# A change to a kernel

A Trainium2 kernel in raw Bass. Each change is traced through the code before it is run; then its result is given, and at the end why.

## The inputs

From the reference program:

~~~python
D_MODEL = 1024
BATCH = 1
SEQ = 512
DEPTH = 2
GRID_W = 64
CTX_LEN = 256
N_EVEN = (DEPTH + 1) // 2
N_ODD = DEPTH // 2
RNN_WIDTH = D_MODEL // 2
LRU_HEADS = 8
LRU_HEAD_DIM = RNN_WIDTH // LRU_HEADS
LRU_CONV = 4
LRU_C = 8.0
LRU_A_MIN = 0.9
LRU_A_MAX = 0.999
HYENA_WIDTH = D_MODEL // 2
HYENA_ORDER = 2
HYENA_SHORT_CONV = 3
FILTER_EMB = 33
FILTER_HIDDEN = 64
HYENA_DECAY_TARGET = 1e-2
HYENA_FAST_PCT = 0.3
HYENA_SLOW_PCT = 1.5
HYENA_SHIFT = 0.05
IN_WIDTH = 2 * RNN_WIDTH + (HYENA_ORDER + 1) * HYENA_WIDTH
CONF_KERNEL = 31
N_EXPERTS = 16
EC_CAPACITY = 2
EXPERT_FF = 1024
N_MOD = 6
EPS = 1e-6
DEPTH_2 = 1
N_MIXERS = 4
MIX_WIDTH = 256
HEAD_DIM = 64
N_HEADS = 4
NORM_EPS = 1e-6
NEG_INF = -1e30
GDN_CONV = 4
GDN_CHUNK = 64
SG_CHUNK = 128
SG_GROUPS = 4
SG_GROUP_DIM = MIX_WIDTH // SG_GROUPS
RWKV_DECAY_RANK = 64
RWKV_A_RANK = 64
RWKV_GN_EPS = 64e-5
RW_WIDTH = 3 * MIX_WIDTH + RWKV_DECAY_RANK + RWKV_A_RANK
NSA_KV_DIM = HEAD_DIM
NSA_CMP_LEN = 32
NSA_SEL_BLOCK = 64
def setup_inputs(seed=0):
    out = dict(first_inputs(seed))
    for name, value in second_inputs(seed + 1).items():
        if name != "x":
            out[name + "_2"] = value
    return out
def setup_inputs(seed=0):
    import zlib
    import numpy as np
    out = dict(_drawn_inputs(seed))
    spreads = {}
    factors = {'conv_a_b': 2.772,
     'lru_br': 51.932,
     'lru_bi': 27.395,
     'conv_b_b': 6.671,
     'filt_freq': 2.904,
     'cf_b1': 8.0,
     'cf_dw_b': 7.293,
     'cf_ln_b': 8.0,
     'cf_b2': 8.0,
     'sg_ln_gain_2': 4.685,
     'sg_ln_bias_2': 32.819,
     'sg_b_s_2': 3.004,
     'rw_w_up_2': 3.293,
     'rw_a0_2': 5.545,
     'rw_k_k_2': 136.26,
     'rw_k_a_2': 3.283,
     'rw_gn_bias_2': 8.0,
     'nsa_cmp_pos_2': 4.99,
     'gdn_norm_2': 2.736,
     'rw_gn_gain_2': 2.978}
    for name, (base, spread) in spreads.items():
        noise = np.random.default_rng([zlib.crc32(name.encode()), seed]).standard_normal(out[name].shape)
        drawn = base * np.exp(spread * noise) if base else spread * noise
        out[name] = jnp.asarray(drawn.astype(out[name].dtype))
    for name, factor in factors.items():
        out[name] = (out[name] * factor).astype(out[name].dtype)
    return out
~~~

## The kernel

This version passes the check below. Parts that the changes do not touch are left out, as marked.

~~~python
import itertools
import math
import numpy as np
import concourse.bass as bass
from concourse import mybir
F32 = mybir.dt.float32
ALU = mybir.AluOpType
ACT = mybir.ActivationFunctionType
AXX = mybir.AxisListType.X
P = 128
T = 512
D = 1024
KD = D // P
NT = T // P
TC = 256
NE = 16
NPAIR = NE // 2
CAP = 2 * T // NE
FF = 1024
# ... lines 20 to 22 left out
CH = 64
# ... lines 24 to 28 left out
NMOD = 6
FEMB, FHID = 33, 64
# ... lines 31 to 37 stand in the diff
LEVELS = 6
HALVES = [slice(0, 64), slice(64, 128)]
QKV, GZ, SU, SV, SZ, RK, RZ, NQ, NKV, NZ, NPROJ = 0, 6, 8, 10, 12, 14, 21, 23, 25, 28, 30
# ... lines 41 to 49 left out
VOFF, _n = {}, 0
for _name, _w in VEC:
# ... lines 52 to 67 stand in the diff
    def put(name, a):
        c[:a.shape[0], COFF[name]:COFF[name] + a.shape[1]] = a
    t64 = np.arange(64)[None, :]
    put("ident", np.eye(P))
    put("ones", np.ones((P, P)))
    put("blk1", (p // 64 == np.arange(P)[None, :] // 64) * 1.0)
    put("i64", (p % 64 == t64) * 1.0)
    put("strict", (p % 64 < t64) * 1.0)
    put("incl", (p % 64 <= t64) * 1.0)
    put("level", np.concatenate([((t64 // b) % 2 == 1) * ((p % 64) // b == t64 // b - 1) * 1.0
                                 for b in (1 << i for i in range(LEVELS))], 1))
    put("reset", np.tile((np.arange(T) % CH != 0)[None, :] * 1.0, (P, 1)))
# ... lines 80 to 82 left out
    put("sela", sel.reshape(4, 256))
    c[32:36, COFF["selb"]:COFF["selb"] + 256] = sel.reshape(4, 256)
    put("iota", np.tile(np.arange(P)[None, :] % 64 + 1, (P, 1)))
# ... lines 86 to 91 stand in the diff
    cd, cm = np.zeros((P, 4, 32)), np.zeros((P, 4, 32))
    for q in range(4):
        d = (128 * q + p) - (16 * np.arange(32)[None, :] + 31)
        cm[:, q] = (d >= 0) & (np.arange(32)[None, :] < NCMP)
        cd[:, q] = np.where(cm[:, q] > 0, d, BIG)
    put("cdist", cd.reshape(P, -1))
    put("cseen", cm[:, :, 0])
    put("tril", (p <= np.arange(P)[None, :]) * 1.0)
    put("sign", (-1.0) ** np.arange(P)[None, :])
    put("signs", (-1.0) ** p)
    put("strip", (p == 32 * np.arange(4)[None, :]) * 1.0)
    put("strip16", (p == 32 * np.arange(4)[None, :] + 16) * 1.0)
    put("eps16", np.where(p % 32 < 16, EPS, EPS * EPS))
# ... lines 105 to 110 left out
def dft_constants():
# ... lines 112 to 128 left out
    w = (2.0 * math.pi / T) * np.arange(T)[:, None]
# ... lines 130 to 136 left out
class Kernel:
    def __init__(self, nc, a, known):
        self.nc, self.a, self.known, self.counted = nc, a, known, {}
# ... lines 140 to 162 stand in the diff
            self.count[name] = 0
        return self.sems[name]
    def up(self, sem, name=None, step=1):
        s = self.sem(sem)
        self.count[sem] += step
        if name is not None:
            assert name not in self.counted, name
            self.counted[name] = (sem, self.count[sem])
        return s, step
    def at(self, name):
        sem, value = self.known[name] if self.known else ("vector", 1)
        return self.sem(sem), value
    def vec(self, ins, name=None):
        ins.then_inc(*self.up("vector", name))
        self.nc.vector.wait_ge(self.sems["vector"], self.count["vector"])
    def act(self, ins, name=None):
# ... lines 179 to 182 left out
    def mm(self, out, lhsT, rhs, start=True, stop=True):
        return self.nc.tensor.matmul(out, lhsT, rhs, start=start, stop=stop, skip_group_check=True)
    def turn(self, out, in_, n=P):
        return self.nc.tensor.transpose(out, in_, self.con("ident", 0, n, 0, n))
# ... lines 187 to 190 left out
        self.counted[name] = (sem, self.count[sem])
    def vector_of(self, name, i=0, n=1, parts=P):
# ... lines 193 to 200 stand in the diff
    def __init__(self, nc, at):
        self.nc, self.next = nc, at
    def sb(self, name, shape):
        t = self.nc.alloc_sbuf_tensor_at(name, shape, F32, offset=self.next)
        self.next += -(-4 * math.prod(shape[1:]) // 32) * 32
        assert self.next <= self.nc.sbuf_usable_end, name
        return t
    def then(self):
        return Place(self.nc, self.next)
# ... lines 210 to 236 left out
        ins = k.mm(k.bank[b][32 * g:32 * g + 32, 0:P], k.con("ones", 0, 32), src[:, g * P:(g + 1) * P], c == 0, c == kd - 1)
# ... lines 238 to 258 left out
def spread_tensor(k, name, b, i=0):
    t = k.nc.tensor
    t.wait_ge(*k.at(f"{name}.strips"))
    k.mm(k.bank[b][:, :], k.con("ones"), k.RS[i][:, :]).then_inc(*k.up("tensor", f"{name}.spread"))
# ... lines 263 to 266 left out
        k.vec(v.scalar_tensor_tensor(out=dst(c), in0=src(c), scalar=k.GA[:, slot, c:c + 1], in1=k.bank[b][:, :],
                                     op0=ALU.mult, op1=ALU.mult), f"{name}.scaled{c}")
def rms_tensor(k, name, kd, n, b=7):
    for c in range(kd):
        k.nc.tensor.wait_ge(*k.at(f"{name}.sq{c}"))
        k.mm(k.bank[b][:, 0:n], k.con("ones"), k.SQ[:, c % 2, 0:n], c == 0, c == kd - 1).then_inc(
# ... lines 273 to 281 left out
def gain_vector(k, slot, norm, off, layer, scale_chunk, r=0):
# ... lines 283 to 287 left out
def project_steps(k, name, sources, free=(None, None)):
    p = k.nc.sync
    for i, src in enumerate(sources):
        last = f"{name}.mm{i - 2}" if i >= 2 else free[i]
        if last:
            p.wait_ge(*k.at(last))
# ... lines 294 to 383 left out
def pair_vector(k, f, name, i, gate, last, between=None):
# ... lines 385 to 416 left out
def dwconv_vector(k, dst, src, n, wname, w0, stride, ntap, lead, bname=None, b0=0, name=None):
    v, last = k.nc.vector, [j for j in range(ntap) if j != lead][-1]
# ... lines 419 to 443 left out
        k.vec(v.scalar_tensor_tensor(out=tmp3, in0=tmp3, scalar=1.0 / d, in1=tmp2, op0=ALU.add, op1=ALU.mult))
    k.vec(v.scalar_tensor_tensor(out=tmp, in0=tmp3, scalar=1.0, in1=tmp, op0=ALU.add, op1=ALU.mult))
    k.vec(v.tensor_scalar(x, x, 0.0, None, ALU.max))
    k.vec(v.scalar_tensor_tensor(out=x, in0=tmp, scalar=2.0, in1=x, op0=ALU.mult, op1=ALU.add), f"{name}.softplus")
# ... lines 448 to 452 left out
ROWS = [(layer, n) for layer in range(2) for n in range(24)]
NEARLY = 4 * KD
def adaln_sync(k, wm, lo, hi, free=()):
    p, slots = k.nc.sync, wm.shape[1]
    for n in range(lo, hi):
        layer, j = ROWS[n]
        if n - slots >= lo:
            p.wait_ge(*k.at(f"ad.row{n - slots}"))
# ... lines 461 to 463 left out
        p.dma_start(wm[:, (n - lo) % slots, :], src).then_inc(*k.up(f"wm{lo}_{(n - lo) % slots}", f"ad.w{n}", 16))
        yield
def adaln_tensor(k, wm, cs, lo, hi, rows):
    t, slots = k.nc.tensor, wm.shape[1]
# ... lines 468 to 481 left out
def turned_tensor(k, g, rows):
    k.nc.tensor.wait_ge(*k.at("consts"))
    k.nc.tensor.wait_ge(*k.at(f"ad.rows{g}"))
    for j in range(4):
        ins = k.turn(k.bank[4 + g % 2][:, j * P:(j + 1) * P], rows[:, j * P:(j + 1) * P])
# ... lines 487 to 501 left out
def mods_vector(k, g):
    v, layer, i = k.nc.vector, g // 3, g % 3
# ... lines 504 to 526 left out
class Mixer:
    def __init__(self, k):
        at = Place(k.nc, k.base)
# ... lines 530 to 532 left out
        late = at.then()
        self.fw = late.sb("dft", [P, 2, 2 * T])
        self.inv = late.sb("idft", [P, 8, T // 2])
        self.pr = late.sb("proj", [P, 20, T])
        lru = late.then()
# ... lines 538 to 549 stand in the diff
        self.rc = top.sb("ctx_rms", [P, TC])
        self.ra = k.SQ[:, :, :].rearrange("p s (c t) -> p (s c) t", c=2)
        self.wm = k.X[:, :, :].rearrange("p (s c) t -> p s (c t)", s=2)
def filter_loads(k, m):
# ... lines 554 to 560 left out
    s.dma_start(k.C[:, 0:NFIRST], a["consts"][:, 0:NFIRST]).then_inc(*k.up("consts", "consts", 16))
# ... lines 562 to 567 left out
def filter_hidden_tensor(k, f, layer):
    t = k.nc.tensor
    t.wait_ge(*k.at(f"sp.w{layer + 1}"))
# ... lines 571 to 579 left out
def opening_tensor(k, m, f, first, second):
    t = k.nc.tensor
    t.wait_ge(*k.at("lru.clear"))
    zeros_tensor(k, m, 1)
    filter_hidden_tensor(k, f, 0)
    t.wait_ge(*k.at("cond"))
# ... lines 586 to 595 left out
    t.wait_ge(*k.at("consts"))
# ... lines 597 to 615 left out
def taps_tensor(k, f, o):
    t, bank = k.nc.tensor, k.bank
    for n in range(2):
# ... lines 619 to 625 left out
        cols = slice(n * P, (n + 1) * P)
# ... lines 627 to 634 left out
    t, bank = k.nc.tensor, k.bank
# ... lines 636 to 659 left out
    k.vec(v.scalar_tensor_tensor(out=dst, in0=q, scalar=-c1, in1=dst, op0=ALU.mult, op1=ALU.add))
    k.vec(v.scalar_tensor_tensor(out=dst, in0=q, scalar=-(2 * math.pi - c1), in1=dst, op0=ALU.mult, op1=ALU.add))
    k.vec(v.tensor_scalar(dst, dst, 3.1415925, -3.1415925, ALU.min, ALU.max), name)
def opening_vector(k, m, f):
    v, bank, SPL = k.nc.vector, k.bank, k.SPL
# ... lines 665 to 713 left out
    v, bank, q, parts = k.nc.vector, k.bank, f.q, f.parts
# ... lines 715 to 732 left out
    k.vec(k.nc.vector.scalar_tensor_tensor(out=dst, in0=src, scalar=k.GA[:, slot, c:c + 1], in1=r, op0=ALU.mult, op1=ALU.mult),
          f"{name}.scaled{c}")
def opening_scalar(k, m, f):
# ... lines 736 to 738 left out
    s.wait_ge(*k.at("cond.clear"))
# ... lines 740 to 748 left out
    s.wait_ge(*k.at("consts"))
# ... lines 750 to 785 left out
def block_sync(k, n):
    if n >= 2:
        k.nc.sync.wait_ge(*k.at(f"in{n - 2}.mm"))
    k.nc.sync.dma_start(k.W[:, n % 2, :, :], k.blocks("w_in", BLOCKS[n])).then_inc(*k.up(f"w{n % 2}", f"in{n}.w", 16))
def block_tensor(k, n, b, last=None):
    t = k.nc.tensor
    t.wait_ge(*k.at(f"in{n}.w"))
    if last:
        t.wait_ge(*k.at(last))
    for c in range(KD):
        ins = k.mm(k.bank[b][:, :], k.W[:, n % 2, c, :], k.H[:, c, :], c == 0, c == KD - 1)
# ... lines 797 to 803 left out
        ins = k.mm(k.bank[6][:, 0:TC], k.W[:, n % 2, c, :], m.xc[:, c, :], c == 0, c == KD - 1)
# ... lines 805 to 819 left out
    t, bank = k.nc.tensor, k.bank
# ... lines 821 to 833 left out
    s, bank = k.nc.scalar, k.bank
# ... lines 835 to 853 left out
    k.vec(v.scalar_tensor_tensor(out=s, in0=a, scalar=1.0, in1=s, op0=ALU.add, op1=ALU.mult))
    k.vec(v.scalar_tensor_tensor(out=h, in0=a, scalar=1.0, in1=h, op0=ALU.add, op1=ALU.mult))
# ... lines 856 to 873 left out
    t, bank = k.nc.tensor, k.bank
# ... lines 875 to 891 left out
    t, bank = k.nc.tensor, k.bank
# ... lines 893 to 903 left out
    v, bank, kf, sd = k.nc.vector, k.bank, m.kf, m.sd
# ... lines 905 to 917 left out
    t, bank = k.nc.tensor, k.bank
# ... lines 919 to 931 left out
    k.vec(v.scalar_tensor_tensor(out=front, in0=front, scalar=bias, in1=b[:, 0:TC], op0=ALU.mult, op1=ALU.add))
    k.vec(v.scalar_tensor_tensor(out=back, in0=back, scalar=bias, in1=b[:, 0:TC], op0=ALU.mult, op1=ALU.add))
# ... lines 934 to 936 left out
def out_weights(k, m, i):
    return k.W[:, i, :, :] if i < 2 else m.we[:, :, :]
def out_sync(k, m, experts):
# ... lines 940 to 946 stand in the diff
            for n in range(1, 4):
                unit_sync(k, experts, n)
        if i == 4:
            p.wait_ge(*k.at(f"hy1.back{KR - 1}"))
            p.wait_ge(*k.at(f"ya{KR - 1}"))
            unit_sync(k, experts, 4)
# ... lines 953 to 958 stand in the diff
    for c in range(4 * q, 4 * q + 4):
        ins = k.mm(k.bank[4 + i % 4][:, :], out_weights(k, m, i % 3)[:, c, :], m.pr[:, 4 + c, :], c == 0, c == KD - 1)
    return ins
def out_tensor(k, m, experts):
# ... lines 963 to 986 left out
        k.vec(v.scalar_tensor_tensor(out=k.X[:, i, :], in0=k.bank[4 + i % 4][:, :], scalar=k.MOD[:, 0, 16 + i, 0:1],
                                     in1=k.X[:, i, :], op0=ALU.mult, op1=ALU.add), f"wo.out{i}")
# ... lines 989 to 991 left out
def mixer0_sync(k, m, experts):
# ... lines 993 to 997 left out
    p.wait_ge(*k.at("lru.clear"))
    p.dma_start(m.gw[0:64, :, 0:64], a["lru_w"][0]).then_inc(*k.up("lru_w0", "lru.w0", 16))
    p.dma_start(m.gw[64:128, :, 64:128], a["lru_w"][1]).then_inc(*k.up("lru_w1", "lru.w1", 16))
# ... lines 1001 to 1006 left out
    rows = adaln_sync(k, m.wm, 2 * KD, NEARLY)
# ... lines 1008 to 1014 stand in the diff
            other_sync(k, m, u)
# ... lines 1016 to 1020 left out
    out_sync(k, m, experts)
def mixer0_tensor(k, m, experts):
    t = k.nc.tensor
    first = adaln_tensor(k, m.filters.wm, k.cs, 0, KD, k.mrow)
    second = adaln_tensor(k, m.filters.wm, k.cs, KD, 2 * KD, k.mrow)
    opening_tensor(k, m, m.filters, first, second)
    t.wait_ge(*k.at(f"mx.shifted{KD - 1}"))
    t.wait_ge(*k.at("lru.w0"))
    t.wait_ge(*k.at("lru.w1"))
# ... lines 1030 to 1057 left out
    t.wait_ge(*k.at("consts.more"))
    fence(k, "layer0", "tensor")
def mixer0_vector(k, m, experts):
# ... lines 1061 to 1101 left out
    v.wait_ge(*k.at("consts.more"))
# ... lines 1103 to 1106 left out
def mixer0_scalar(k, m):
# ... lines 1108 to 1122 left out
    s.wait_ge(*k.at("consts.more"))
    fence(k, "layer0", "scalar")
NEARLIER = (0, 1, 2, 3, 4, 7)
class Experts:
# ... lines 1127 to 1133 stand in the diff
        self.sl = at.sb("slots" + L, [P, NT, NE])
        work = k.W[:, 0, :, :].rearrange("p k c -> p (k c)")
        self.left = work[0:3 * NE, 0:T].rearrange("p (s t) -> p s t", s=2)
        self.best = work[0:3 * NE, 512:512 + CAP]
        self.late, self.both = work[0:NE, 576:576 + CAP], work[0:NE, 640:640 + CAP]
        self.bar, self.over = work[0:NE, 704:705], work[0:NE, 705:706]
# ... lines 1140 to 1142 left out
        self.pm = at.sb("pick" + L, [P, NT, 2, CAP])
        self.pt, self.tok = k.R, k.mrow
        self.place = k.nc.alloc_sbuf_tensor_at("place" + L, [P, 1], mybir.dt.uint32, offset=at.next)
        at.next += 32
# ... lines 1147 to 1166 stand in the diff
        self.order = sorted(up + down, key=lambda x: x[0])
        self.unit = {x: n for n, x in enumerate(self.order)}
        self.halved = (NRING, len(self.order) - 2, len(self.order) - 1)
    def used(self, n):
        i, q, e, j = self.order[n]
        return f"{self.name}.down{i}.{e}.{j}" if q == 2 else f"{self.name}.up{i}.{e}.{j}.{q}"
def router_sync(k, m):
    k.nc.sync.dma_start(m.rt[:, :, :], k.a["router"][m.layer].rearrange("p (k e) -> p k e", k=KD)).then_inc(
        *k.up("router", f"{m.name}.router", 16))
def unit_sync(k, m, n, h=None):
    i, q, e, j = m.order[n]
    dst = m.ring[n % NRING]
    if q == 2:
        src = k.a["exp_w2"][m.layer].rearrange("i f j p (k c) -> i f j p k c", k=4)[i, e, j]
    else:
        src = k.a[f"exp_w{q}"][m.layer].rearrange("e j p (k f) -> e j p k f", k=4)[2 * i + e, j]
    if h is None:
        k.nc.sync.dma_start(dst, src).then_inc(*k.up(f"ring{n % NRING}", f"{m.name}.w{n}", 16))
# ... lines 1185 to 1187 left out
def experts_sync(k, m, early):
    p, last = k.nc.sync, len(m.order)
    for n in range(last - 2):
        if n in early:
            continue
        if n in m.halved:
            for h in range(2):
# ... lines 1195 to 1201 stand in the diff
        for n in (last - 2, last - 1):
            if h == 0:
                p.wait_ge(*k.at(m.used(n - NRING)))
# ... lines 1205 to 1211 left out
def router_vector(k, m):
    v = k.nc.vector
    gain_vector(k, 2, "norm2_g", 8 * m.layer, m.layer, 32)
# ... lines 1215 to 1232 left out
        ins = k.mm(b[:, P:P + NE], k.con("ones"), m.sh[:, :], False, True)
    ins.then_inc(*k.up("tensor", f"{m.name}.n.sum{c}"))
def route_tensor(k, m):
    t, bank, name = k.nc.tensor, k.bank, m.name
# ... lines 1237 to 1243 left out
        ins = k.turn(bank[2][0:3 * NE, n * P:(n + 1) * P], flat[:, n * NE:(n + 3) * NE])
# ... lines 1245 to 1252 left out
    slots, mark = bank[1][:, 0:2 * NT * NE].rearrange("p (n q e) -> p n q e", n=NT, q=2), m.mark
# ... lines 1254 to 1256 left out
    k.mm(slots[:, :, 1, :], m.overs, k.con("ident", 0, NE, 0, NE).unsqueeze(1).broadcast_to([NE, NT, NE]), False, True).then_inc(
# ... lines 1258 to 1267 left out
def route_scalar(k, m):
    s, bank, name = k.nc.scalar, k.bank, m.name
# ... lines 1270 to 1274 left out
    for n in range(NT):
# ... lines 1276 to 1279 left out
        s.dma_start(k.a[f"rows{m.layer}"][n * P:(n + 1) * P, :], m.ht[:, n, :]).then_inc(*k.up(f"{name}.rows{n}", f"{name}.kept{n}", 16))
def route_vector(k, m):
    v, bank, name, SM = k.nc.vector, k.bank, m.name, k.SM
# ... lines 1283 to 1316 left out
    v.wait_ge(*k.at(f"{name}.slots"))
    slots = bank[1][:, 0:2 * NT * NE].rearrange("p (n q e) -> p n q e", n=NT, q=2)
    k.vec(v.tensor_tensor(m.mark[:, :, :, :], m.mark[:, :, :, :], slots, ALU.mult))
    k.vec(v.tensor_tensor(m.sl[:, :, :], m.mark[:, :, 0, :], m.mark[:, :, 1, :], ALU.add))
def tell_vector(k, m):
    v = k.nc.vector
# ... lines 1323 to 1329 stand in the diff
    iota = k.con("iota", 0, CAP).unsqueeze(1).unsqueeze(1).broadcast_to([P, NT, 2, CAP])
    so = m.sl[:, :, 2 * i:2 * i + 2].unsqueeze(3).broadcast_to([P, NT, 2, CAP])
    k.vec(k.nc.vector.tensor_tensor(picked(m, i)[:, :, :, :], iota, so, ALU.is_equal), f"{m.name}.pick{i}")
def places_tensor(k, m, i):
    t, b = k.nc.tensor, k.bank[7 if i else 5]
    t.wait_ge(*k.at(f"{m.name}.told" if i < 2 else f"{m.name}.pick{i}"))
    for n in range(NT):
        ins = k.mm(b[:, 0:NE + 1], picked(m, i)[:, n, :, :].rearrange("p e c -> p (e c)"), m.told[:, n, :], n == 0, n == NT - 1)
# ... lines 1338 to 1353 left out
def rows_pool(k, m):
# ... lines 1355 to 1357 left out
    for i in range(NPAIR - NFETCH, NPAIR):
# ... lines 1359 to 1361 left out
        g.indirect_dma_start(rows_of(m, i), None, k.a[f"rows{m.layer}"], bass.IndirectOffsetOnAxis(m.place[:, 0:1], 0)).then_inc(
# ... lines 1363 to 1365 left out
def gather_tensor(k, m, i, h):
    t, b = k.nc.tensor, k.bank[6 + h]
    t.wait_ge(*k.at(f"{m.name}.gate{i}" if i else f"{m.name}.pick0"))
# ... lines 1369 to 1398 left out
def up_tensor(k, m, i, e, between=None):
    t = k.nc.tensor
    for j in range(2):
        if e == 0 and i + j:
            t.wait_ge(*k.at(f"{m.name}.xs{i}.{j}"))
        for q, w in ((0, 1), (1, 3)):
# ... lines 1405 to 1414 left out
            ins.then_inc(*k.up("tensor", m.used(n)))
            if between and j == q == 0:
                between()
def up_scalar(k, m, i, e):
    k.nc.scalar.wait_ge(*k.at(m.used(m.unit[i, 3, e, 1])))
# ... lines 1420 to 1425 left out
    t, bank = k.nc.tensor, k.bank
    t.wait_ge(*k.at(f"{m.name}.hs{i}.{e}"))
    for c in range(4):
        ins = k.turn(bank[2 + e][:, c * P:(c + 1) * P], m.hs[:, e, c * P:(c + 1) * P])
# ... lines 1430 to 1435 left out
def scatter_tensor(k, m, i, chunks=range(KD)):
    t, back = k.nc.tensor, 4 if i == NPAIR - 1 else 2
    t.wait_ge(*k.at(f"{m.name}.pt{i}"))
    for c in chunks:
# ... lines 1440 to 1442 left out
        k.mm(scatter_bank(k, i, c)[:, :], m.yy[:, c * P:(c + 1) * P], m.pt[:, :]).then_inc(
# ... lines 1444 to 1448 left out
        k.vec(v.scalar_tensor_tensor(out=k.X[:, c, :], in0=scatter_bank(k, i, c)[:, :], scalar=k.MOD[:, m.layer, 40 + c, 0:1],
                                     in1=k.X[:, c, :], op0=ALU.mult, op1=ALU.add), f"{m.name}.add{i}.{c}")
def down_weights(m, n):
    return m.ring[n % NRING].rearrange("p k c -> p (k c)").rearrange("p (g c e t) -> p g c e t", g=2, c=4, e=2)
def down_tensor(k, m, i, f, j):
# ... lines 1454 to 1460 left out
    ins.then_inc(*k.up("tensor", m.used(n)))
# ... lines 1462 to 1481 left out
def experts_tensor(k, m, behind):
    t, bank = k.nc.tensor, k.bank
# ... lines 1484 to 1488 left out
    for i in range(NPAIR):
        more = i + 1 < NPAIR
# ... lines 1491 to 1575 left out
        at = Place(k.nc, k.base)
        self.wm = at.sb("cf_wmod", [P, 8, 2048])
        low, at = at.then(), Place(k.nc, k.base + 14 * 8192)
# ... lines 1579 to 1588 left out
def expand_sync(k, m):
    for i in range(KD):
        if i >= 2:
            k.nc.sync.wait_ge(*k.at(f"c1.d{i - 2}"))
        for e in range(2):
            k.nc.sync.dma_start(m.fast.w[i % 2][:, e, :, :], k.blocks("cf_w1", i + KD * (1 - e))).then_inc(
# ... lines 1595 to 1675 left out
        k.vec(v.scalar_tensor_tensor(out=u[:, :], in0=m.v[:, :] if i in SEVEN else b[:, :], scalar=bias, in1=gs[:, :],
                                     op0=ALU.add, op1=ALU.mult), f"c1.mult{i}")
# ... lines 1678 to 1685 left out
def mixer1_sync(k, m, experts):
# ... lines 1687 to 1690 left out
    blocks = pairs_sync(k, m.fast, "c2", [k.blocks("cf_w2", c) for c in range(KD)], (f"c1.d{KD - 2}", f"c1.d{KD - 1}"))
# ... lines 1692 to 1703 left out
    t, bank = k.nc.tensor, k.bank
# ... lines 1705 to 1760 left out
    v, bank = k.nc.vector, k.bank
# ... lines 1762 to 1792 left out
        at = Place(k.nc, k.base)
        self.pj = at.sb("proj2", [P, NPROJ, T])
        self.sl = at.sb("proj2_small", [96, T])
        self.ys = at.sb("mixer_out", [P, 8, T])
# ... lines 1797 to 1809 left out
        self.at, self.til, self.qt, self.aq, self.kh = (d.sb("delta_" + n, [P, 4, T]) for n in ("at", "til", "qt", "aq", "kh"))
# ... lines 1811 to 1813 left out
        self.z3, self.up = self.ys[:, 4, :], self.ys[:, 5, 0:256]
# ... lines 1815 to 1828 left out
        self.pt = n.sb("scores_t", [P, 2, 8 * P])
# ... lines 1830 to 1836 left out
def fast_sync(k, m):
    p = k.nc.sync
    for i in range(NPAIRS):
        if i >= 2:
            p.wait_ge(*k.at(f"w2.d{i - 2}"))
        for e in range(2):
            p.dma_start(m.fw[:, i % 2, e, :, :], k.blocks("w_in_2", 2 * i + e)).then_inc(
                *k.up(f"fw{i % 2}{e}", f"w2.w{i}.{e}", 16))
def fast_tensor(k, m):
    t, H = k.nc.tensor, k.H
# ... lines 1847 to 1903 left out
    v, H, ft, early = k.nc.vector, k.H, m.ft, early_vector(k, m)
# ... lines 1905 to 1943 left out
    k.vec(v.tensor_tensor_scan(t1, k.con("reset", p1=4), x, 0.0, ALU.mult, ALU.add))
# ... lines 1945 to 1956 left out
        k.vec(v.scalar_tensor_tensor(out=y, in0=lw, scalar=k.vector_of("rw_mu_2", c), in1=y, op0=ALU.mult, op1=ALU.add),
              f"rw.mixed{c}")
# ... lines 1959 to 1984 left out
ORDER = [NPROJ + 8 * q + m for m in range(KD) for q in range(4)]
# ... lines 1986 to 1988 left out
class Gates:
    def __init__(self, k, m):
        PJ = m.pj
# ... lines 1992 to 1998 left out
def gates_sync(k, g):
    p = k.nc.sync
    for j in range(FAST):
        p.wait_ge(*k.at(f"gates.mm{j - 2}" if j >= 2 else "small.mm"))
        p.dma_start(k.W[:, j % 2, :, :], k.blocks("w_in_2", ORDER[j])).then_inc(*k.up(f"w{j % 2}", f"gates.w{j}", 16))
    for i in range(NFAST):
        p.wait_ge(*k.at(f"gates.d{i - 2}" if i >= 2 else f"gates.mm{FAST - 1}" if i else "inverse.vector"))
        for e in range(2):
            p.dma_start(g.w[i % 2][:, e, :, :], k.blocks("w_in_2", ORDER[FAST + 2 * i + e])).then_inc(
                *k.up(f"gates_w{i % 2}{e}", f"gates.pw{i}.{e}", 16))
    p.wait_ge(*k.at(f"gates.d{NFAST - 2}"))
    for j in range(LATE, len(ORDER)):
        p.dma_start(g.block(k, j), k.blocks("w_in_2", ORDER[j])).then_inc(*k.up(f"gates_w0{j % 2}", f"gates.w{j}", 16))
# ... lines 2012 to 2021 left out
        ins = k.mm(b[:, :], w[:, c, :], k.H[:, c, :], c == 0, c == KD - 1)
# ... lines 2023 to 2027 left out
    t, H, a, b = k.nc.tensor, k.H, k.bank[3], k.bank[7]
# ... lines 2029 to 2151 left out
    v, H, t = k.nc.vector, k.H, g.t
# ... lines 2153 to 2174 left out
def head_sums_tensor(k, name, after, src, b):
    k.nc.tensor.wait_ge(*k.at(after))
    k.mm(k.bank[b][:, :], k.con("blk1"), src).then_inc(*k.up("tensor", name))
# ... lines 2178 to 2182 left out
        ins = k.mm(k.bank[b][32 * g:32 * g + 32, 0:P], m.heads[:, 32 * i:32 * i + 32], src[:, g * P:(g + 1) * P], i == 0, last)
# ... lines 2184 to 2200 left out
def head_square_scalar(k, name, after, dst, src, scale=1.0):
# ... lines 2202 to 2206 left out
    k.vec(v.scalar_tensor_tensor(out=x, in0=k.bank[b][:, :], scalar=-1.0 / HD, in1=x, op0=ALU.mult, op1=ALU.add),
          f"{name}.centred{i}")
# ... lines 2209 to 2211 left out
    k.vec(v.scalar_tensor_tensor(out=x, in0=x, scalar=gain, in1=k.bank[b][:, :], op0=ALU.mult, op1=ALU.mult), f"{name}.scaled{i}")
# ... lines 2213 to 2230 left out
def gdn_prepare_tensor(k, m, filler):
# ... lines 2232 to 2246 left out
    for p in range(2):
        q, key, val = PJ[:, p, :], PJ[:, 2 + p, :], PJ[:, 4 + p, :]
        t.wait_ge(*k.at("gp0.done" if p else "gp.scaled3"))
        k.mm(bank[0][:, :], k.con("sela", p * P, P, 0, 4), SL[0:4, :])
        k.mm(bank[1][:, :], k.con("selb", p * P, P, 32, 36), SL[32:36, :]).then_inc(*k.up("tensor", f"gp{p}.spread"))
# ... lines 2252 to 2288 left out
def gdn_prepare_vector(k, m):
# ... lines 2290 to 2303 left out
    for p in range(2):
        q, key, val = PJ[:, p, :], PJ[:, 2 + p, :], PJ[:, 4 + p, :]
# ... lines 2306 to 2363 left out
def rwkv_prepare_tensor(k, m):
# ... lines 2365 to 2371 left out
    for p in range(2):
        r, key, val = PJ[:, RK + p, :], PJ[:, RK + 2 + p, :], PJ[:, RK + 4 + p, :]
# ... lines 2374 to 2398 left out
def rwkv_prepare_scalar(k, m):
    s, bank, PJ = k.nc.scalar, k.bank, m.pj
    lw, L, aa, e = PJ[:, 12, :], PJ[:, 13, :], k.mrow[:, :], k.R[:, :]
# ... lines 2402 to 2426 left out
def rwkv_prepare_vector(k, m):
    v, bank, PJ = k.nc.vector, k.bank, m.pj
    lw, L, aa, kk, e = PJ[:, 12, :], PJ[:, 13, :], k.mrow[:, :], m.z3[:, :], k.R[:, :]
# ... lines 2430 to 2432 left out
    for p in range(2):
        r, key, val = PJ[:, RK + p, :], PJ[:, RK + 2 + p, :], PJ[:, RK + 4 + p, :]
# ... lines 2435 to 2523 left out
class Deltas:
    def __init__(self, k, m):
        PJ = m.pj
# ... lines 2527 to 2531 left out
def products_tensor(k, *products):
    last = {}
    for n in range(NCH):
        c = slice(n * CH, (n + 1) * CH)
        for name, b, left, right, halves, start in products:
            for r, o in zip(HALVES, halves):
                last[name] = k.mm(k.bank[b][o, c], left[r, c], right[r, c], start)
            if n == NCH - 1:
                last[name].then_inc(*k.up("tensor", name))
def below_pool(k, m, d, level, p):
    mask = k.con("level", level * CH, CH)
    k.pool(k.nc.gpsimd.tensor_tensor(fm3(d.lt[level % 2][:, p, :], NCH), fm3(m.at[:, p, :], NCH),
# ... lines 2544 to 2550 stand in the diff
    for p in range(4):
        below_pool(k, m, d, 1, p)
    for lv in range(2, LEVELS):
# ... lines 2554 to 2716 left out
def spatial_tensor(k, m, filler):
# ... lines 2718 to 2741 left out
    for c in range(2):
# ... lines 2743 to 2750 left out
        k.nc.tensor.matmul(bank[6][0:32, 0:32], one, one, start=True, stop=True).then_inc(*k.up("tensor", f"sp.mixed{c}"))
# ... lines 2752 to 2771 left out
def spatial_vector(k, m):
# ... lines 2773 to 2778 left out
    head_root_vector(k, m, "sp", m.rt[:, 0, :], m.ys[:, 0, :])
# ... lines 2780 to 2785 left out
    for c in range(2):
        y = m.ys[:, 2 + c, :]
        v.wait_ge(*k.at(f"sp.mixed{c}"))
        k.vec(v.tensor_tensor(y, PJ[:, SU + c, :], bank[4 + c][:, :], ALU.mult))
        k.vec(v.tensor_tensor(y, y, PJ[:, SZ + c, :], ALU.mult))
    fence(k, "spatial", "vector")
# ... lines 2792 to 2797 stand in the diff
    t.wait_ge(*k.at("ky.sigmoid"))
    for n in range(NT):
# ... lines 2800 to 2876 left out
def scores_tensor(k, m, n):
    t, bank = k.nc.tensor, k.bank
    c, hp, _ = UNITS[n]
    n1, n2, _ = blocks_of(m, c)
    q = m.pj[:, NQ + hp, c * P:(c + 1) * P]
    if n >= 2:
        t.wait_ge(*k.at(f"at{n - 1}.biased1.2"))
# ... lines 2884 to 2894 left out
def turned_weights_tensor(k, m, n):
    t, bank = k.nc.tensor, k.bank
    c, hp, u = UNITS[n]
# ... lines 2898 to 2907 stand in the diff
    blocks = blocks_of(m, c)[2]
# ... lines 2909 to 2917 stand in the diff
    scores_tensor(k, m, 0)
    scores_tensor(k, m, 1)
# ... lines 2920 to 2926 left out
    for n in range(1, last + 1):
        turned_weights_tensor(k, m, n)
        if n + 3 <= last:
            scores_tensor(k, m, n + 3)
        elif n + 2 == last:
            t.wait_ge(*k.at("mg.w0"))
            t.wait_ge(*k.at(f"at{last}.biased1.2"))
# ... lines 2934 to 2937 left out
def biased_vector(k, m, n):
    v, bank = k.nc.vector, k.bank
    c, hp, u = UNITS[n]
# ... lines 2941 to 2952 left out
def weights_vector(k, m, n):
    v = k.nc.vector
    c, hp, u = UNITS[n]
    tot = m.ms[:, u:u + 2, 3:6]
    v.wait_ge(*k.at(f"at{n}.exp"))
    k.vec(v.reciprocal(tot, tot))
    k.vec(v.tensor_tensor(tot, tot, m.gt[:, c, 6 * hp:6 * hp + 6].rearrange("p (h b) -> p h b", b=3), ALU.mult))
    for b, (lo, hi) in enumerate(spans_of(c)):
        if hi - lo <= P:
            x = m.sc[:, u:u + 2, lo:hi]
            k.vec(v.tensor_tensor(x, x, tot[:, :, b:b + 1].broadcast_to([P, 2, hi - lo]), ALU.mult),
                  f"at{n}.weights" if b == 2 else None)
        else:
            for e in range(2):
                x = m.sc[:, u + e, lo:hi]
                k.vec(v.tensor_scalar(x, x, m.ms[:, u + e, 3 + b:4 + b], None, ALU.mult))
def out_heads_vector(k, m, n):
    v = k.nc.vector
# ... lines 2971 to 2977 stand in the diff
    biased_vector(k, m, 1)
    weights_vector(k, m, 0)
# ... lines 2980 to 2989 stand in the diff
    c, hp, u = UNITS[n]
    for e in range(2):
# ... lines 2992 to 2996 left out
def turned_weights_scalar(k, m, n):
    s = k.nc.scalar
    c, hp, u = UNITS[n]
    j = len(blocks_of(m, c)[2]) - 1
    for e in range(2):
        bb, pt = (k.bank[4 + 2 * e], k.bank[5 + 2 * e]), m.pt[:, e, :]
# ... lines 3003 to 3018 left out
def merge_sync(k, m):
# ... lines 3020 to 3022 left out
    for c in range(KD):
        if c >= 2:
            p.wait_ge(*k.at(f"mg.y{c - 2}.3"))
        p.dma_start(m.wm[:, c % 2, :, :], k.blocks("w_branch", c)).then_inc(*k.up(f"merge_w{c % 2}", f"mg.w{c}", 16))
# ... lines 3027 to 3043 left out
def merge_vector(k, m):
    v = k.nc.vector
    for c in range(KD):
        row, sg = m.mix[:, c, :], m.sg[:, c % 2, :, :]
        v.wait_ge(*k.at(f"mg.g{c}"))
        for q in range(4):
# ... lines 3050 to 3053 left out
            else:
                k.vec(v.tensor_tensor(sg[:, q, :], sg[:, q, :], y, ALU.mult))
# ... lines 3056 to 3061 stand in the diff
    merge_sync(k, m)
    fence(k, "attended", "sync")
    last = f"gates.mm{len(ORDER) - 1}"
    all_steps(pairs_sync(k, m.fast, "w3", [k.blocks("w_out_2", i) for i in range(KD)], (last, last)))
def second_tensor(k, m):
    t, bank = k.nc.tensor, k.bank
    t.wait_ge(*k.at("ws.scaled"))
    for c in range(KD):
        if c == 4:
            spread_tensor(k, "n2", 5, 1)
# ... lines 3072 to 3077 stand in the diff
    spatial_tensor(k, m, filler)
    weave(filler, gdn_prepare_tensor(k, m, filler), rwkv_prepare_tensor(k, m))
# ... lines 3080 to 3164 left out
        k.vec(v.scalar_tensor_tensor(out=k.X[:, c, :], in0=k.X[:, c, :], scalar=k.vector_of("final_g", c), in1=bank[4][:, :],
                                     op0=ALU.mult, op1=ALU.mult))
# ... lines 3167 to 3172 stand in the diff
    spatial_vector(k, m)
    weave(None, gdn_prepare_vector(k, m), rwkv_prepare_vector(k, m))
# ... lines 3175 to 3197 left out
def build(nc, a, known):
    k = Kernel(nc, a, known)
    nc.sync.dma_start(k.V[:, :], a["vecs"]).then_inc(*k.up("vecs", "vecs", 16))
    mixer0, experts0, mixer1, experts1, second = Mixer(k), Experts(k, 0), Conformer(k), Experts(k, 1), Second(k)
# ... lines 3202 to 3215 left out
    mixer1_tensor(k, mixer1, experts1)
    def both_sums(c):
        two_sums_tensor(k, experts1, c)
    experts_tensor(k, experts1, both_sums)
    second_tensor(k, second)
    for m in (experts0, experts1):
# ... lines 3222 to 3226 left out
    experts_sync(k, experts0, NEARLIER)
    fence(k, experts0.name, "sync")
# ... lines 3229 to 3235 stand in the diff
    for c in range(KD):
        p.wait_ge(*k.at(f"n3.out{c}"))
# ... lines 3238 to 3248 left out
def arrange(inp):
# ... lines 3250 to 3285 left out
    cols = np.r_[0:768, 776:3592, 3604:7956]
# ... lines 3287 to 3298 left out
def program(make, shapes):
    known, nc = {}, None
    for _ in range(2):
# ... lines 3302 to 3304 left out
        for layer in range(2):
            a[f"rows{layer}"] = nc.dram_tensor(f"token_rows{layer}", (T, D), F32, kind="Internal").ap()
# ... lines 3307 to 3319 left out
~~~

## The check

Each version is built for the chip and then run in the instruction-level simulator with its race detector on. The run must end, and the outputs must be finite and agree with the reference within bounds. A version can fail by a data race, a semaphore race, a deadlock, NaN or inf, wrong values, a read of memory that it has not written, or a refusal by the build. The simulator fills memory that was never written with NaN and refuses most reads of bytes that still belong to an earlier tile.

## Change 1, to the kernel above

~~~diff
--- before.py
+++ after.py
@@ -31,7 +31,7 @@
 BIG = 1e30
 NCMP = T // 16 - 1
 SLOPES = [2.0 ** (-8.0 * (h + 1) / 4) for h in range(4)]
-NRING = 9
+NRING = 10
 NSEARCH = 8
 NFETCH = 3
 SCRATCH = 1024
@@ -52,16 +52,17 @@
     VOFF[_name] = _n
     _n += _w
 NVEC = _n
-CONST = [("ident", 128), ("ones", 128), ("sign", 128), ("signs", 1), ("blk1", 128), ("i64", 64), ("strict", 64), ("incl", 64),
-         ("level", LEVELS * 64), ("reset", 512), ("sela", 256), ("selb", 256),
-         ("iota", 128), ("dist", 512), ("distw", 384), ("cdist", 4 * 32), ("cseen", 4),
-         ("tril", 128), ("strip", 4), ("strip16", 4), ("eps16", 1)]
+CONST = [("ident", 128), ("ones", 128), ("sign", 128), ("signs", 1),
+         ("iota", 128), ("tril", 128), ("strip", 4), ("strip16", 4), ("eps16", 1), ("token", 4),
+         ("blk1", 128), ("i64", 64), ("strict", 64), ("incl", 64), ("level", LEVELS * 64), ("reset", 512), ("sela", 256),
+         ("selb", 256), ("dist", 512), ("distw", 384), ("cdist", 4 * 32), ("cseen", 4)]
 COFF, _n = {}, 0
 for _name, _w in CONST:
     COFF[_name] = _n
     _n += _w
 NCONST = _n
-NFIRST = COFF["blk1"]
+NFIRST, NKEPT = COFF["iota"], COFF["blk1"]
+NPAD = 4 * FF - KD * P - (NCONST - NKEPT)
 def shape_constants():
     c = np.zeros((P, NCONST), np.float32)
     p = np.arange(P)[:, None]
@@ -86,6 +87,7 @@
     m = np.arange(512)[None, :]
     d = p + 384 - m
     put("dist", np.where(d >= 0, d, BIG))
+    put("token", p + P * np.arange(4)[None, :])
     m = np.arange(384)[None, :]
     d = p + 256 - m
     put("distw", np.where((d >= 0) & (d < 256), d, BIG))
@@ -140,23 +142,28 @@
         self.sems, self.count = {}, {}
         sb = lambda name, shape: nc.alloc_sbuf_tensor(name, shape, F32)
         self.V = sb("vecs", [P, NVEC])
-        self.C = sb("consts", [P, NCONST])
+        self.C = sb("consts", [P, NKEPT])
         self.X = sb("residual", [P, KD, T])
         self.H = sb("normed", [P, KD, T])
         self.R = sb("rms", [P, T])
         self.SQ = sb("squares", [P, 2, T])
+        at = -(-nc.sbuf_base // 32) * 32
+        self.L = sb("late_consts", [P, NPAD + NCONST - NKEPT])
         self.W = sb("wring", [P, 2, KD, P])
+        self.slot = nc.alloc_sbuf_tensor_at("unit_slot", [P, 4, FF], F32, offset=at)
         self.MOD = sb("mods", [P, 2, 48, 2])
         self.SM = sb("small", [P, 64])
         self.mrow = sb("mod_rows", [P, 512])
         self.RT = self.mrow[:, :].rearrange("p (i t) -> p i t", t=P)
         self.RS = [self.R, self.SQ[:, 0, :]]
         self.GA = sb("gains", [P, 5, 8])
+        self.cond = -(-nc.sbuf_base // 32) * 32
         self.cs = sb("cond", [P, KD, 32])
         self.LW = sb("lru_state", [P, 2, 4])
         self.SPL = sb("lru_rate", [P, 3, 8])
         self.bank = [nc.alloc_psum_tensor(f"bank{i}", [P, 512], F32) for i in range(8)]
         self.base = -(-nc.sbuf_base // 32) * 32
+        self.spare = self.base + (NRING - 3) * 16 * FF + 16 * D + 7168
     def sem(self, name):
         if name not in self.sems:
             self.sems[name] = self.nc.alloc_semaphore(name)
@@ -193,8 +200,10 @@
         o = VOFF[name] + i
         return self.V[0:parts, o:o + n]
     def con(self, name, i=0, n=None, p0=0, p1=P):
-        o = COFF[name] + i
-        return self.C[p0:p1, o:o + (n if n is not None else dict(CONST)[name] - i)]
+        o, n = COFF[name] + i, n if n is not None else dict(CONST)[name] - i
+        if o < NKEPT:
+            return self.C[p0:p1, o:o + n]
+        return self.L[p0:p1, NPAD + o - NKEPT:NPAD + o - NKEPT + n]
     def blocks(self, name, i):
         return self.a[name][i].rearrange("p (k c) -> p k c", c=P)
 class Place:
@@ -538,12 +547,11 @@
         self.slot = lru.sb("lru_slots", [P, 2, 2, 3, T])
         more = lru.then()
         self.tmp = lru.sb("lru_tmp", [P, 2, 2, T])
-        self.we = lru.sb("w_more", [P, KD, P])
         hy = late.then()
         self.sd = hy.sb("z_spectrum", [P, 2, NT, RW])
         self.zt = hy.sb("z_tm", [P, 4, RW])
         self.xz = [self.pr[:, 0:KR, :].rearrange("p c (q t) -> p c q t", q=2), more.sb("z_halves", [P, KR, 2, T // 2])]
-        k.mixed = lru.next
+        self.we = Place(k.nc, k.spare + 16 * FF).sb("w_more", [P, KD, P])
         self.other = lru.then().sb("lru_other", [P, 2, T])
         top = Place(k.nc, (k.nc.sbuf_usable_end - 4 * (KD * TC + TC)) // 32 * 32)
         self.xc = top.sb("ctx", [P, KD, TC])
@@ -940,7 +948,6 @@
     p = k.nc.sync
     for i in range(KD):
         if i == 3:
-            p.wait_ge(*k.at("cc3.mm"))
             router_sync(k, experts)
             unit_sync(k, experts, 0)
             p.wait_ge(*k.at(f"hy1.product{NT - 1}"))
@@ -953,6 +960,8 @@
         if i == 5:
             p.wait_ge(*k.at(f"hy1.out{KR - 1}"))
             unit_sync(k, experts, 7)
+        if i == 2:
+            p.wait_ge(*k.at("cc3.mm"))
         p.wait_ge(*k.at(f"in{18 + i}.mm" if i < 2 else "in19.mm" if i == 2 else f"wo.mm{i - 3}"))
         p.dma_start(out_weights(k, m, i % 3), k.blocks("w_out", i)).then_inc(*k.up(f"wo{i % 3}", f"wo.w{i}", 16))
 def out_half_tensor(k, m, i, q):
@@ -1008,7 +1017,7 @@
     p.wait_ge(*k.at(f"mx.scaled{KD - 1}"))
     next(rows)
     next(rows)
-    p.dma_start(k.C[:, NFIRST:], a["consts"][:, NFIRST:]).then_inc(*k.up("consts_more", "consts.more", 16))
+    p.dma_start(k.C[:, NFIRST:], a["consts"][:, NFIRST:NKEPT]).then_inc(*k.up("consts_more", "consts.more", 16))
     for n in range(2, 20):
         block_sync(k, n)
         for u in OTHERS_WITH.get(n, ()):
@@ -1127,7 +1136,7 @@
     def __init__(self, k, layer):
         L, at = f"_{layer}", Place(k.nc, k.base)
         self.layer, self.name = layer, f"e{layer}"
-        ring = at.sb("experts" + L, [P, NRING - 2, 4, FF])
+        ring = at.sb("experts" + L, [P, NRING - 3, 4, FF])
         self.ht = at.sb("h_tm" + L, [P, NT, D])
         self.told = at.sb("probs" + L, [P, NT, NE + 1])
         self.pb = self.told[:, :, 0:NE]
@@ -1147,20 +1156,20 @@
         self.gate = at.sb("gate" + L, [P, 2, 2])
         self.yy = at.sb("y" + L, [P, D])
         self.pm0 = self.yy[:, 0:512].rearrange("p (n e c) -> p n e c", n=NT, e=2)
-        top = Place(k.nc, (k.nc.sbuf_usable_end - 2336) // 32 * 32)
+        top = Place(k.nc, (k.nc.sbuf_usable_end - 2336) // 32 * 32 if layer else k.spare - 2336)
         self.rt = top.sb("router" + L, [P, KD, NE])
         self.sh = top.sb("router_shift" + L, [P, NE])
         self.raw = top.sb("raw" + L, [P, P + NE])
         self.rs = top.sb("roots" + L, [P, NT])
-        self.rg = (at if layer else top).sb("router_gain" + L, [P, KD + 1, 32])
-        late = Place(k.nc, k.mixed)
+        self.rg = (Place(k.nc, k.cond) if layer else top).sb("router_gain" + L, [P, KD + 1, 32])
+        late = Place(k.nc, k.spare)
         assert at.next <= late.next
         spare = late.sb("spare" + L, [P, 4, FF])
         self.hst = late.sb("hs_t" + L, [P, 2, 4, P])
         assert layer == 0 or late.next <= k.nc.sbuf_usable_end
         self.xs = k.W[:, 1, :, :]
-        self.ring = [spare[:, :, :]] + [ring[:, n, :, :] for n in range(NRING - 2)]
-        self.ring += [k.H[:, :, :].rearrange("p (k c) t -> p k (c t)", k=4)]
+        self.ring = [spare[:, :, :]] + [ring[:, n, :, :] for n in range(NRING - 3)]
+        self.ring += [k.H[:, :, :].rearrange("p (k c) t -> p k (c t)", k=4), k.slot[:, :, :]]
         self.hs = k.SQ
         up = [(i, q, e, j) for i in range(NPAIR) for e in range(2) for j in range(2) for q in (1, 3)]
         down = [(i, 2, f, j) for i in range(NPAIR) for f in range(2) for j in range(2)]
@@ -1195,7 +1204,9 @@
                 p.wait_ge(*k.at(f"{m.name}.begun" if h == 0 else m.used(n - NRING)))
                 unit_sync(k, m, n, h)
             continue
-        if n >= NRING:
+        if n == NRING - 1:
+            p.wait_ge(*k.at(f"{m.name}.pick0"))
+        elif n >= NRING:
             p.wait_ge(*k.at(m.used(n - NRING)))
         unit_sync(k, m, n)
     for h in range(2):
@@ -1323,7 +1334,7 @@
     k.vec(v.memset(m.pt[:, :], 1.0))
     k.vec(v.tensor_tensor_scan(m.tok[:, :], m.pt[:, :], m.pt[:, :], -1.0, ALU.mult, ALU.add))
     for n in range(NT):
-        k.vec(v.tensor_copy(m.told[:, n, NE:NE + 1], k.con("dist", 384 - P * n, 1)), f"{m.name}.told" if n == NT - 1 else None)
+        k.vec(v.tensor_copy(m.told[:, n, NE:NE + 1], k.con("token", n, 1)), f"{m.name}.told" if n == NT - 1 else None)
 def picked(m, i):
     return m.pm if i else m.pm0
 def pick_vector(k, m, i):
@@ -2544,7 +2555,7 @@
                                      mask.unsqueeze(1).broadcast_to([P, NCH, CH]), ALU.mult), f"lv{level}.below{p}")
 def levels_pool(k, m):
     g, d = k.nc.gpsimd, Deltas(k, m)
-    g.wait_ge(*k.at("consts.more"))
+    g.wait_ge(*k.at("consts.late"))
     for p, ready in ((0, "gp0.done"), (2, "rp0.at"), (1, "gp1.done"), (3, "rp1.at")):
         g.wait_ge(*k.at(ready))
         below_pool(k, m, d, 0, p)
@@ -2792,6 +2803,7 @@
 UNITS = [(n // 2, n % 2, 2 * (n % 3)) for n in range(2 * NT)]
 FIRST = ((0, 2), (1, 5))
 NBANKS = (1, 2, 5, 6)
+APART = 5
 def keys_tensor(k, m):
     t, bank, PJ = k.nc.tensor, k.bank, m.pj
     yield
@@ -2898,10 +2910,12 @@
     t.wait_ge(*k.at(f"at{n}.weights"))
     for e in range(2):
         for j, (o, w, _) in enumerate(blocks_of(m, c)[2]):
-            if n and e == 1 and j == 4:
+            if n and e == 1 and j == 4 and n <= APART:
                 t.wait_ge(*k.at(f"at{n - 1}.out"))
             ins = k.turn(bank[4 + 2 * e + j // 4][0:w, (j % 4) * P:(j % 4 + 1) * P], m.sc[:, u + e, o:o + w])
         ins.then_inc(*k.up("tensor", f"at{n}.turned{e}"))
+def mixed_bank(k, n):
+    return k.bank[3 if n >= APART else 7]
 def mixed_tensor(k, m, n):
     t, bank = k.nc.tensor, k.bank
     c, hp, u = UNITS[n]
@@ -2909,9 +2923,11 @@
     t.wait_ge(*k.at(f"at{n}.pt1"))
     if n:
         t.wait_ge(*k.at(f"at{n - 1}.out"))
+    if n == APART:
+        t.wait_ge(*k.at(f"at{len(UNITS) - 1}.biased1.2"))
     for j, (o, w, val) in enumerate(blocks):
         for e, r in enumerate(HALVES):
-            ins = k.mm(bank[7][r, 0:P], val, m.pt[0:w, e, j * P:(j + 1) * P], j == 0, j == len(blocks) - 1)
+            ins = k.mm(mixed_bank(k, n)[r, 0:P], val, m.pt[0:w, e, j * P:(j + 1) * P], j == 0, j == len(blocks) - 1)
     ins.then_inc(*k.up("tensor", f"at{n}.mixed"))
 def attention_tensor(k, m, filler):
     t, last = k.nc.tensor, len(UNITS) - 1
@@ -2971,7 +2987,7 @@
     c, hp, u = UNITS[n]
     cols = slice(c * P, (c + 1) * P)
     v.wait_ge(*k.at(f"at{n}.mixed"))
-    k.vec(v.tensor_tensor(m.ys[:, 6 + hp, cols], k.bank[7][:, 0:P], m.pj[:, NZ + hp, cols], ALU.mult), f"at{n}.out")
+    k.vec(v.tensor_tensor(m.ys[:, 6 + hp, cols], mixed_bank(k, n)[:, 0:P], m.pj[:, NZ + hp, cols], ALU.mult), f"at{n}.out")
 def attention_vector(k, m, filler):
     last = len(UNITS) - 1
     biased_vector(k, m, 0)
@@ -2980,10 +2996,12 @@
     all_steps(filler)
     biased_vector(k, m, 2)
     for n in range(last + 1):
-        if n + 1 <= last:
+        if n + 3 <= last:
             weights_vector(k, m, n + 1)
-        if n + 3 <= last:
             biased_vector(k, m, n + 3)
+        elif n + 2 == last:
+            weights_vector(k, m, last - 1)
+            weights_vector(k, m, last)
         out_heads_vector(k, m, n)
 def exponentials_scalar(k, m, n):
     s = k.nc.scalar
@@ -3056,6 +3074,7 @@
                 k.vec(v.tensor_tensor(row, row, sg[:, q, :], ALU.add), f"mg.out{c}" if q == 3 else None)
 def second_sync(k, m):
     p = k.nc.sync
+    p.dma_start(k.L[:, NPAD:], k.a["consts"][:, NKEPT:]).then_inc(*k.up("consts_late", "consts.late", 16))
     fast_sync(k, m)
     gates_sync(k, m.gates)
     fence(k, "keys", "sync")
@@ -3072,6 +3091,7 @@
         ins = k.mm(bank[6][0:96, :], k.W[:, 0, c, 0:96], k.X[:, c, :], c == 0, c == KD - 1)
     ins.then_inc(*k.up("tensor", "small.mm"))
     spread_tensor(k, "n1", 4, 0)
+    t.wait_ge(*k.at("consts.late"))
     fast_tensor(k, m)
     fence(k, "proj2", "tensor")
     filler, d = gates_tensor(k, m.gates), Deltas(k, m)
@@ -3167,6 +3187,7 @@
 def second_vector(k, m):
     v, bank = k.nc.vector, k.bank
     two_norms_vector(k)
+    v.wait_ge(*k.at("consts.late"))
     fast_vector(k, m)
     fence(k, "proj2", "vector")
     d = Deltas(k, m)
@@ -3229,7 +3250,7 @@
     mixer1_sync(k, mixer1, experts1)
     fence(k, "layer1", "sync")
     experts_sync(k, experts1, range(5))
-    p.wait_ge(*k.at(f"{experts1.name}.slots"))
+    p.wait_ge(*k.at(experts1.used(max(n for n in range(len(experts1.order)) if n % NRING == NRING - 1))))
     p.dma_start(k.W[:, 0, :, 0:96], a["w_small"].rearrange("p (k c) -> p k c", c=96)).then_inc(*k.up("w0", "ws", 16))
     fence(k, experts1.name, "sync")
     second_sync(k, second)
~~~

### Trace

Step 1. Hunks in order.
- `NRING` 9 to 10.
- `CONST` is reordered, `token` is added, and `NKEPT` and `NPAD` appear.
- `shape_constants` fills `token`.
- `Kernel`: `C` shrinks to `NKEPT`; `L`, `slot` (over `L` and part of `W`), `cond` and `spare` are new.
- `con` picks `C` or `L`.
- `Mixer`: `we` moves to `spare + 16*FF`; `k.mixed` is gone.
- `out_sync`: the `cc3.mm` wait moves from i=3 to i=2.
- `consts.more` stops at `NKEPT`.
- `Experts`: ring of `NRING - 3`, `top` and `rg` moved, ring slot 9 is `k.slot`.
- `experts_sync`: unit 9 waits for `pick0`.
- `tell_vector` reads `token`; `levels_pool` waits for `consts.late`.
- Attention: `APART`, bank 3 or 7 for `mixed`, reordered vector loop.
- `second_sync` loads `L`; tensor and vector wait for it.
- `build`: the `w_small` load waits for a later unit.

Step 2. Constants. The first four names take 128+128+128+1 = 385 columns, so `NFIRST` is 385, as before. Then iota 128, tril 128, strip 4, strip16 4, eps16 1 and token 4 give `NKEPT` = 654. The rest is 128+192+384+512+512+512+384+128+4 = 2756. `NPAD` = 4096−1024−2756 = 316, so `L` is 3072 wide. `con` at `o = NKEPT` reads `L[:, 316]`, and `L[:, NPAD:]` is loaded from `consts[:, NKEPT:]`, which agrees. The old `dist` column 384−128n held p+128n, and `token` column n holds p+128n. The values are equal.

Step 3. Does `k.slot` touch `xs`? The slot is 4096 floats: 3072 of `L`, then 1024, which is exactly `W[:, 0]`. `xs` is `W[:, 1]`. This holds if `L` begins at the rounded `at`; the allocator's alignment is not shown, but the sizes after `L` are all multiples of 32 bytes.

Step 4. Who still uses `W[:, 0]` when unit 9 lands? `left`, `best`, `late`, `both`, `bar` and `over` are routing scratch. Vector waits for `slots`, the tensor result that consumes `m.overs`, and forms `m.sl`; `pick0` compares `m.sl`. `p.wait_ge(*k.at(f"{m.name}.pick0"))` therefore follows the routing chain. Can it deadlock? `pick0` needs routing only, no unit at or beyond 9. Lines 1140 to 1142 are left out, so another alias there cannot be checked.

Step 5. Ring arithmetic. `order` holds 64+32 = 96 units. Slots: 0 spare, 1 to 7 ring, 8 `H`, 9 `slot`. Unit 10 is halved and reuses slot 0 behind `begun` and `used(0)`; unit 11 waits for `used(1)`; unit 19 waits for `used(9)`; unit 89 waits for `used(79)`. Units 94 and 95 wait for `used(84)` and `used(85)`. The largest n with n%10==9 is 89, so `w_small` waits for `used(89)`, the last reader of slot 9. The load into `L` comes later on the same sync stream, after that wait. Both overwrites of slot 9 are ordered.

Step 6. Who reads `L` before its load? Tensor waits for `consts.late` before `fast_tensor`, vector before `fast_vector`, pool in `levels_pool`. `spread_tensor` before the tensor wait uses `ones`, which is kept. Printed users of `blk1`, `level`, `reset`, `sela` and `selb` all belong to the second part. No printed scalar use of a late name exists.

Step 7. Experts layout. `spare` is base + 114688 + 16384 + 7168 = base+138240. After `ht` come told 288, sl 256, pm 2048, place 32, gate 32 and yy 4096, together 6752, leaving 416 bytes for the omitted lines 1140 to 1142. That the assertion `at.next <= late.next` holds cannot be proved, though nothing printed breaks it.

Step 8. Layer 0 `top` spans spare−2336 to spare: 512+64+576+32+1152 = 2336, exactly. It lies over the upper part of `yy`. `pm0` ends at base+135776 without omitted bytes, and `top` begins at base+135904. `yy` as an expert result comes after routing, when router weights and sums are spent.

Layer 1 `rg` is 1152 bytes at `cond`: cs 1024, LW 32 and SPL 96 total 1152, ending at `base`. Is `cs` still wanted? `gain_vector(k, 2, ..., 32)` for layer 1 needs modulation chunks from 32 on, the last group, whose rows consumed `cs`. The LRU state is layer 0 only in what is printed.

Step 9. `we` at spare+16384 may cover `xc`. The `cc3.mm` wait now stands at i=2, before the load of `we`, and sync runs in order, so `router_sync` and unit 0 at i=3 still follow it. `rt` of layer 0 now lies lower, beside `tmp`, `z_halves` or `other`; the start of those depends on omitted lines 530 to 532, so this is not settled. `other` already lay under unit 0 at `k.mixed` at the same point of the stream.

Step 10. Attention, vector order, `last` = 7. n=0: weights 1, biased 3, out 0. n=4: weights 5, biased 7, out 4. n=5: weights 6, weights 7, out 5. n=6 and 7: out only. Every unit gets its weights once.

Does weights 7 before out 5 cause a cycle? It waits for `at7.exp`. If scalar reaches that only after copying unit 6, tensor must turn 6: it needs `at6.weights` (done) and skips the `at5.out` wait, since 6 > `APART`. `mixed` 5 waits for `at5.pt1`, `at4.out` and `at7.biased1.2`, none of which needs weights 7. `mixed` 6 waits for `at5.out`, but exp 7 cannot lie behind that unless scalar copies unit 7 first, which itself needs weights 7. No cycle.

Step 11. Banks. `turned` writes bank 7 at e=1, j=4. For n=5 it still waits for `at4.out`, since unit 4 sits in bank 7. For n=6 and 7 the previous product is in bank 3, and `pt1` of the previous unit precedes through `mixed`. Without j=4 at n=5, `mixed` 5 waits for `at4.out` itself. Bank 3 is entered after the last `biased1.2`, when scores are read out; `mixed` 6 and 7 wait for the previous `out`.

Might merge matmuls issued after the n=5 waits use bank 3? Lines 2934 to 2937 and 3027 to 3043 are left out, so that stays open. The Trainium skill says two engines on one bank and quadrant collide, so this is the main exposure.

Step 12. Weighing. No printed line gives a fault. Open risks are bank 3 against the merge, `rt` over `z_halves`, and the 416 bytes. The riskiest new access is unit 9 into `W[:, 0]` and `L`, closed by the `pick0` wait and, at the end, by the wait for `used(89)`. The byte totals that come out exact (2336, 1152, 4096 floats) suggest a fitted layout. The forecast is a pass.

Verdict before the run: it passes the check (chance of passing: 69 in 100).

### Result

The version passed the check. It also gave the right result on a Trainium2 chip.

## Why change 1 passed

A near version failed with a data race:

~~~text
RaceCondition: Single-core race (core 0)
WRITE(router_0_85) without proper synchronization with prior op WRITE(w_more_73) that updates wo2 to 16, but this WRITE only waited on wo2 >= 0. Both are SDMA packets (numbered per (queue, engine) ring, over the whole run, in the order their producers registered them): prior is packets on HWDGE queue of SP (qSPDynamicHW) engines 0,1,2,3,4,5,6,7,8,9,10,11,12,13,14,15 (#77 on engine 0); current is packets on HWDGE queue of SP (qSPDynamicHW) engines 0,1,2,3,4,5,6,7,8,9,10,11,12,13,14,15 (#78 on engine 0): same ring (engine 0), but no packet from #77 up to (not including) #78 carries DMB or WB, an [cut]
[cut]
~~~

From that version to this one:

~~~diff
--- before.py
+++ after.py
@@ -1157,5 +1157,5 @@
         self.yy = at.sb("y" + L, [P, D])
         self.pm0 = self.yy[:, 0:512].rearrange("p (n e c) -> p n e c", n=NT, e=2)
-        top = Place(k.nc, (k.nc.sbuf_usable_end - 2336) // 32 * 32)
+        top = Place(k.nc, (k.nc.sbuf_usable_end - 2336) // 32 * 32 if layer else k.spare - 2336)
         self.rt = top.sb("router" + L, [P, KD, NE])
         self.sh = top.sb("router_shift" + L, [P, NE])
~~~

The place most easily broken is where layer 0's router weights land. `we` now sits at `k.spare + 16 * FF`, and `out_sync` loads it at i=2 on the SP queue. At i=3 `router_sync` issues another SP load, with no wait on `wo2` between them.

The near version kept `top` for layer 0 at `k.nc.sbuf_usable_end - 2336`. Its message names the pair: `router_0` written after `w_more` with no wait on `wo2` beyond `wo2 >= 0`. The two therefore shared bytes.

The rule comes from the message and from the Trainium skill's DMA page: two DMA writes to the same bytes are not ordered by sharing a queue or engine; a wait that shows the first one complete, such as one on its completion semaphore, orders them. Sharing the ring gave no protection.

In this version `else k.spare - 2336` puts the router tiles at `k.spare - 2336` up to `k.spare`. `we` takes 4096 bytes from `k.spare + 16384`, so the two are disjoint and need no order. The moved `cc3.mm` wait covers `xc`, not this pair.

In the kernel before the change `we` was an LRU-side tile below `k.mixed`, and the router sat at the end of SBUF over `xc` behind `cc3.mm`. The version with change 1 passed the simulator and also gave the right result on a chip.

The trace in hindsight. The recounts hold: 654, 2756, 316, 2336, 1152, 6752, 416, 96 units, last slot-9 unit 89.

No step tested `router_0` against `w_more`. Step 8 found where the new `top` lies and step 9 placed `we`, but neither asked why `top` moved; step 12 named unit 9 as the riskiest access instead.

Steps 7, 8, 9 and 11 rested on left-out lines. The pass settles, for the simulator, the 416 bytes, `rt` over its neighbours and bank 3 against the merge; the chip result shows right output, without proving each order there.

To carry over. When a change moves a DMA destination into space near the end of SBUF, list every other DMA destination there and check that two loads on one queue are either disjoint or separated by a wait from which the first one's completion follows.
